# A change to a kernel

A Trainium2 kernel in raw Bass. Each change is traced through the code before it is run; then its result is given, and at the end why.

## The inputs

From the reference program:

~~~python
D_MODEL = 1024
BATCH = 1
SEQ = 512
DEPTH = 2
GRID_W = 64
CTX_LEN = 256
HEAD_DIM = 64
N_HEADS_A = 8
N_KV_A = 2
N_HEADS_B = 8
N_KV_B = 2
BRANCH_WIDTH = 512
CONV_K = 3
WINDOW = 128
Q_BLOCK = 128
N_BRANCH = 3
N_EXPERTS = 16
EXPERT_HIDDEN = 1024
CAPACITY_FACTOR = 2
ROPE_BASE = 10000.0
EPS = 1e-6
NEG_INF = -1e30
KV_A = N_KV_A * HEAD_DIM
KV_B = N_KV_B * HEAD_DIM
KV_END = 2 * KV_A + 2 * KV_B
OFF_QA = KV_END
OFF_QB = OFF_QA + N_HEADS_A * HEAD_DIM
OFF_CONV = OFF_QB + N_HEADS_B * HEAD_DIM
OFF_GATE = OFF_CONV + 3 * BRANCH_WIDTH
PROJ_WIDTH = OFF_GATE + N_BRANCH * D_MODEL
DEPTH_2 = 1
A_HEAD_DIM = 64
A_HEADS_PER_GROUP = 4
A_GROUPS = ((128, 1), (512, 4), (2048, 16))
A_HEADS = A_HEADS_PER_GROUP * len(A_GROUPS)
A_WIDTH = A_HEADS * A_HEAD_DIM
A_OUT = A_HEADS_PER_GROUP * A_HEAD_DIM
A_ROT_DIM = A_HEAD_DIM // 4
A_ROPE_THETA = 500000.0
B_HEADS = 8
B_NOPE = 64
B_ROPE = 32
B_QK = B_NOPE + B_ROPE
B_V = 64
B_Q_RANK = 512
B_KV_RANK = 256
B_ROPE_THETA = 10000.0
def setup_inputs(seed=0):
    out = dict(first_inputs(seed))
    for name, value in second_inputs(seed + 1).items():
        if name != "x":
            out[name + "_2"] = value
    return out
def setup_inputs(seed=0):
    import zlib
    import numpy as np
    out = dict(_drawn_inputs(seed))
    spreads = {}
    factors = {'g_mix': 3.532,
     'g_ffn': 4.627,
     'qg_a': 8.0,
     'kg_a': 8.0,
     'qg_b': 8.0,
     'kg_b': 8.0,
     'sink_b': 8.0,
     'b_gate_2': 64.0,
     'mla_q_norm_2': 22.68,
     'norm_mix_pre_2': 6.072,
     'mla_kv_norm_2': 8.0,
     'w_o_a_2': 3.127,
     'norm_mix_post_2': 8.0,
     'norm_mlp_pre_2': 8.0,
     'norm_mlp_post_2': 21.702}
    for name, (base, spread) in spreads.items():
        noise = np.random.default_rng([zlib.crc32(name.encode()), seed]).standard_normal(out[name].shape)
        drawn = base * np.exp(spread * noise) if base else spread * noise
        out[name] = __import__('jax').numpy.asarray(drawn.astype(out[name].dtype))
    for name, factor in factors.items():
        out[name] = (out[name] * factor).astype(out[name].dtype)
    return out
~~~

## The kernel

This version passes the check below. Parts that the changes do not touch are left out, as marked.

~~~python
from contextlib import ExitStack
import numpy as np
import concourse.bass as bass
from concourse import mybir
F32 = mybir.dt.float32
BF16 = mybir.dt.bfloat16
F32R = mybir.dt.float32r
U32 = mybir.dt.uint32
ALU = mybir.AluOpType
ACT = mybir.ActivationFunctionType
AX = mybir.AxisListType.X
D = 1024
# ... lines 13 to 15 left out
KD = 8
# ... lines 17 to 58 left out
    at, off = {}, 0
    for n, a in parts.items():
        at[n] = (off, a.shape[1])
# ... lines 62 to 71 left out
    def up(self, stage, *name):
        self.n += 1
        assert self.settled or (stage, name) not in self.value
        self.value[stage, name] = self.n
        return self.sem, 1
    def at(self, stage, *name):
        return self.sem, self.value[stage, name] if self.settled else 1
class Banks:
    def __init__(self, tiles):
        self.tiles, self.of, self.held = tiles, {}, {}
# ... lines 82 to 84 left out
    def take(self, key, *freed):
        tile, when = self.queue.pop(0)
        self.queue.append((tile, freed))
        self.of[key] = tile
        return tile, when
    def in_order(self):
        at = {id(tile): n for n, tile in enumerate(self.tiles)}
        self.queue.sort(key=lambda x: at[id(x[0])])
    def hold(self, key, *freed):
        tile, when = self.queue.pop(0)
        self.held[key] = (tile, freed)
        self.of[key] = tile
# ... lines 97 to 100 left out
    def then_inc(self, sem, by):
        return self
    def wait_ge(self, sem, value):
        return self
    def matmul(self, *a, **k):
        return self
# ... lines 107 to 112 left out
    def wait_ge(self, sem, value):
        if self.counts.get(id(sem), 0) < value:
            self.counts[id(sem)] = value
            self.e.wait_ge(sem, value)
# ... lines 117 to 132 left out
        self.tensor_copy, self.tensor_reduce, self.reciprocal = e.tensor_copy, e.tensor_reduce, e.reciprocal
        self.max, self.match_replace, self.memset, self.stream_shuffle = e.max, e.match_replace, e.memset, e.stream_shuffle
        self.max_index, self.transpose = e.max_index, e.transpose
class Weights:
    def __init__(self, key, slots):
        self.key, self.slots = key, slots
        self.pieces, self.units, self.n, self.unit, self.plain, self.heads = [], [], 0, {}, {}, set()
    def split(self, name, cols, *pieces):
        first, size = self.n, 0
        for srcs, many in pieces:
# ... lines 143 to 145 left out
        self.unit[name] = len(self.units)
# ... lines 147 to 152 left out
class Slots:
    def __init__(self, aps, sems, once=0, first=None):
        self.aps, self.sems, self.count, self.n, self.turn = aps, sems, [0] * len(sems), 0, len(aps) - once
        self.first = first or range(len(aps))
# ... lines 157 to 175 left out
def build(nc, I, cst, cmask, crope, at, out):
    ctx = ExitStack()
    with ctx:
        def sb(name, cols, dt=F32):
            return ctx.enter_context(nc.sbuf_tensor(name, [128, cols], dt))
        def sem(name):
            return ctx.enter_context(nc.semaphore(name))
        arena_at = -(-nc.sbuf_base // 32) * 32
        arena = sb("arena", 4 * 6144)
        AR = lambda a, n: arena[:, a:a + n]
        XT = AR(0, 6144).rearrange("p (k t) -> p k t", k=KD)
        R1, R2 = 12288, 18432
        tmp_at = -(-nc.sbuf_base // 32) * 32
        tmp = sb("tmp", 5632)
        C = sb("consts", cst.shape[1])
        K = lambda n: C[:, at[n][0]:at[n][0] + at[n][1]]
        MB = sb("maskb", NMASK, BF16)
        ones = sb("ones", 128)
        PT = sb("PT", 256)
        mod = sb("mod", 2 * 96)
# ... lines 196 to 198 left out
        eps = sb("eps", 1)
        wr = sb("wr", 256)
        sm = sb("sm", 64)
        aff = sb("aff", 192)
        ring = sb("ring", KEPT * SLOT)
        rows = tmp[:, 4864:5120]
        whole = ctx.enter_context(nc.psum_tensor("ps", [128, 4096], F32))
        bank = Banks([whole[:, 1024 * i:1024 * i + 1024] for i in range(4)])
# ... lines 207 to 209 left out
        s_c, s_m, s_x, s_r, s_out, s_rows, s_sk, s_cr = (
            sem(n) for n in ("s_c", "s_m", "s_x", "s_r", "s_out", "s_rows", "s_sk", "s_cr"))
# ... lines 212 to 215 left out
        s_hs = sem("s_hs")
# ... lines 217 to 225 left out
        p_pt, p_xt, p_mod, p_modt, dn, p_bo, p_n, a_hd, a_sc, a_tr, a_pv, p_br, p_rt, p_xs, e_in, e_tr, e_dn, e_cb, p_out = signals(
            "p_pt", "p_xt", "p_mod", "p_modt", "dn", "p_bo", "p_n", "a_hd", "a_sc", "a_tr", "a_pv", "p_br", "p_rt", "p_xs",
            "e_in", "e_tr", "e_dn", "e_cb", "p_out")
        c_st, c_mod, hi, c_xh, c_ev, c_sq, c_ln, c_ex, n_sq, n_ln, n_rs, a_ex, a_pt, a_rb, g_sg, r_act, c_xs, e_si, e_y, c_out = signals(
            "c_st", "c_mod", "hi", "c_xh", "c_ev", "c_sq", "c_ln", "c_ex", "n_sq", "n_ln", "n_rs", "a_ex", "a_pt", "a_rb", "g_sg",
            "r_act", "c_xs", "e_si", "e_y", "c_out")
        d_st, d_mod, d_md, lo, d_y, d_xl, d_sw, d_z, d_s, d_o, d_cv, a_rm, a_ng, a_su, a_rc, a_tl, a_ov, d_wg, d_xo, r_dve, e_hb, e_ht, e_st, d_lz, d_ff, d_an, d_out = signals(
            "d_st", "d_mod", "d_md", "lo", "d_y", "d_xl", "d_sw", "d_z", "d_s", "d_o", "d_cv", "a_rm", "a_ng", "a_su", "a_rc", "a_tl", "a_ov",
            "d_wg", "d_xo", "r_dve", "e_hb", "e_ht", "e_st", "d_lz", "d_ff", "d_an", "d_out")
        l_rc, l_na, l_ma, l_an = signals("l_rc", "l_na", "l_ma", "l_an")
# ... lines 236 to 245 left out
        def select_memory(l):
# ... lines 247 to 251 left out
            m.rows = m.stack.enter_context(nc.sbuf_tensor(f"rows{l}", [128, 1024 * n], F32))[:, :].rearrange("p (c d) -> p c d", c=n)
            return m
        def expert_memory(l):
            m = Mem()
            m.stack = ctx.enter_context(ExitStack())
            if l:
                m.hbuf = AR(10240, 2048)
                m.stack.enter_context(nc.sbuf_tensor("early1", [128, EARLY[1] * SLOT], F32))
# ... lines 260 to 264 left out
            m.stack.enter_context(nc.sbuf_tensor("apart", [128, 512], F32))
# ... lines 266 to 273 left out
        with nc.sbuf_tensor("ada", [128, 12288], F32) as ada:
# ... lines 275 to 291 left out
        QUERIES, MERGED1, RING1, EARLY1, CONVOLVED, HALF_MERGED, VALUES, STRIPS = (0, 1), 2, (3, 4, 5), range(6, 12), (12, 13), 14, 15, 16
        identb = MB[:, MI:MI + 128]
        ident = K("ident")
# ... lines 295 to 297 left out
        modv = mod[:, :].rearrange("p (l j w) -> p l j w", l=2, w=2)
        A1v = A1[:, :].rearrange("p (l m k w) -> p l m k w", l=2, m=2, w=2)
        MR0 = TR = tmp[:, 3840:4352]
        ACC = [tmp[:, 4352 + 512 * i:4864 + 512 * i] for i in (0, 1)]
        RS = tmp[:, 5376:5632].rearrange("p (s q w b) -> p s q w b", s=2, q=4, w=2)
# ... lines 303 to 305 left out
        sqr = [tmp[:, i * 768:(i + 1) * 768] for i in range(2)]
        rst = tmp[:, 1536:2304]
        raw2 = [tmp[:, 2304 + i * 768:3072 + i * 768] for i in range(2)]
        work = [tmp[:, i * 768:(i + 1) * 768] for i in range(5)]
        stat = [sm[:, 8 * i:8 * i + 8] for i in range(8)]
        xload = AR(R1, 6144).rearrange("p (c d) -> p c d", c=6)
        QO = AR(6144, 6144).rearrange("p (c t) -> p c t", c=8)
        MG = AR(R1, 6144).rearrange("p (c t) -> p c t", c=8)
        OC = AR(R2, 3072).rearrange("p (c t) -> p c t", c=4)
        KT = AR(R2 + 3072, 1536).rearrange("p (c t) -> p c t", c=2)
        VT = AR(R2 + 4608, 1536).rearrange("p (c d) -> p c d", c=6)
        XS0 = AR(R1, 3072).rearrange("p (b k c) -> p b k c", b=4, k=8)
        XS1 = AR(R1, 4096).rearrange("p (b k c) -> p b k c", b=4, k=8)
# ... lines 319 to 322 left out
        qol, ocl, brh = (nc.alloc_sbuf_tensor_at(n, [128, c], F32R, offset=arena_at + 4 * o)[:, :].rearrange("p (c t) -> p c t", t=T0)
                         for n, o, c in (("qol", 6144, 6144), ("ocl", R2, 3072), ("brh", R2 + 3072, 3072)))
        GX = gx[:, :].rearrange("p (g t) -> p g t", g=8)
        YX = [[[y[:, 1024 * j:1024 * j + 1024] for j in (0, 1)] for y in ys] for ys in ((y0, y1), (y2, y3))]
        LISTS = [[AR(R2 + 768 * i, 768) for i in range(4)], [AR(10240 + 512 * i, 512) for i in range(4)]]
        affT = aff[:, 0:96].rearrange("p (t e) -> p t e", t=6)
        TAKE, PICK = aff[:, 96:112].bitcast(U32), aff[:, 112:144]
# ... lines 330 to 335 stand in the diff
               **{(0, k): ADA_L[:, 1024 * (k - 3):1024 * (k - 3) + 1024] for k in range(3, 8)},
               **{(1, k): AR(6144 + 1024 * k, 1024) for k in range(6)},
               **{(1, k): ADA_H[:, 3072 + 1024 * (k - 6):3072 + 1024 * (k - 6) + 1024] for k in (6, 7)}}
        ORDER = {0: [(0, k) for k in range(5)], 1: [(0, k) for k in range(5, 8)] + [(1, k) for k in range(6)], 2: [(1, 6), (1, 7)]}
        PARTS = ((0,), (1,))
        def ada_columns(h, k):
# ... lines 342 to 350 left out
        def spread(groups, slots):
            tasks = iter([(g, c) for g in groups for c in range(5)])
            return {slot: [x for _, x in zip(range(many), tasks)] for slot, many in slots}
# ... lines 354 to 454 left out
        for i, of in enumerate(ES[1].sems):
# ... lines 456 to 463 left out
        def halves_of(X, u):
            first, last, cols, size = X.units[u]
# ... lines 466 to 468 left out
        def split_pieces(X, u):
            first, last = X.units[u][:2]
# ... lines 471 to 480 left out
        def act_high(e, X, u, only=None):
# ... lines 482 to 484 left out
            for q, (s, srcs, many, kind, what, arrived) in split_pieces(X, u)[slice(None) if only is None else slice(only, only + 1)]:
# ... lines 486 to 489 left out
                e.activation(in_heads(X, u, m.WH[:, o:o + many]), heads_of(X, u, halves.aps[s], many), ACT.Copy).then_inc(*hi.up(X.key, q))
        def dve_low(e, X, u, only=None):
# ... lines 492 to 499 left out
        def sp_dense(e, X, before, between={}):
# ... lines 501 to 509 left out
        def pe_linear3(e, X, name, M, T, key, *freed, low=None):
# ... lines 511 to 523 left out
            i.then_inc(*dn.up(X.key, u))
        def pe_values3(e, X, name, chunks, low, key, *freed, behind=None):
# ... lines 526 to 534 left out
            first = X.units[u][0]
            for k in range(KD):
                if k % 4 == 0:
                    e.wait_ge(*lo.at(X.key, first + k // 4))
# ... lines 539 to 544 left out
                if k == 3:
                    i.then_inc(*dn.up(X.key, u, "half"))
                if behind and k < KD - 1:
                    behind(k)
            i.then_inc(*dn.up(X.key, u))
        def aside(t, c):
            return t[:, 2 * c:2 * c + 2, 512:768]
        def act_aside(e, X, what, src, c):
            m = MD[int(X.key[1])]
            e.activation(aside(m.XH, c), src[:, c, 0:NX].rearrange("p (h t) -> p h t", h=2), ACT.Copy).then_inc(*c_xh.up(X.key, what, c))
# ... lines 555 to 559 left out
        def pe_aside(e, X, name, what, M, kn, o, last, key, *freed):
# ... lines 561 to 572 left out
            if last:
                i.then_inc(*dn.up(X.key, u))
            else:
                i.then_inc(*p_br.up(X.key, "aside", name, o))
        def pe_mod(e, part, ks):
# ... lines 578 to 589 left out
            if ks[-1] == KD - 1:
                i.then_inc(*p_mod.up("mod", part))
        def act_mod(e, part):
            e.wait_ge(*p_mod.at("mod", part))
            for h in PARTS[part]:
                e.activation(MR0[:, 256 * h:256 * h + 256], bank.of["mod"][:, 512 * h:512 * h + 256], ACT.Copy).then_inc(*c_mod.up("mod", h))
        def pe_modt(e, part):
            ps = bank.of["mod"]
            for h in PARTS[part]:
                e.wait_ge(*c_mod.at("mod", h))
# ... lines 600 to 602 left out
                i.then_inc(*p_modt.up("mod", 0, h))
            if part == len(PARTS) - 1:
                bank.back("mod")
        def dve_mod(e, part):
            for h in PARTS[part]:
                e.wait_ge(*p_modt.at("mod", 0, h))
# ... lines 609 to 618 left out
        def dve_gain(e, pair, many=2):
# ... lines 620 to 635 left out
                        e.tensor_scalar(ACC[w], src, csv[:, 0, w:w + 1], None, ALU.mult).then_inc(*d_md.up("mod", g, k, w))
# ... lines 637 to 651 left out
        def pe_fold(e, pair):
# ... lines 653 to 658 left out
            sums = RS[:, pair % 2, :, 0:many].rearrange("p q w (k g) -> p g q w k", g=4)
# ... lines 660 to 670 left out
            e.tensor_tensor(o, ps, b.unsqueeze(3).broadcast_to([128, 4, 4, many]), ALU.add).then_inc(*d_mod.up("mod", pair, 1))
            if n2 != 1:
                dve_gain(e, pair, many)
        def act_square(e, stage, k, src, T, bufs, total=None, seen=lambda t: t):
# ... lines 675 to 696 left out
        def act_square_tail(e, stage, k, many, src, T, bufs, total, seen=lambda t: t):
# ... lines 698 to 724 left out
        def pe_total(e, stage, kn, T, total, last):
            pe_norm_take(e, stage)
            ps = bank.of["norm", stage]
            e.wait_ge(*l_na.at(stage, kn - 2))
            for a, b in segs(T):
                e.matmul(ps[:, a:b], ones[:, :], total[:, a:b], start=True, stop=False)
            e.wait_ge(*n_sq.at(stage, kn - 1))
            for a, b in segs(T):
                i = e.matmul(ps[:, a:b], ones[:, :], last[:, a:b], start=False, stop=True)
            i.then_inc(*p_n.up(stage, kn - 1))
        def act_rstd(e, stage, kn, T, n):
            r = rst[:, 0:T]
            e.wait_ge(*p_n.at(stage, kn - 1))
            e.activation(r, bank.of["norm", stage][:, 0:T], ACT.Ln, bias=eps[:, 0:1], scale=1.0 / n).then_inc(*n_ln.up(stage))
            e.wait_ge(*n_ln.at(stage))
            e.activation(r, r, ACT.Exp, scale=-0.5).then_inc(*n_rs.up(stage))
# ... lines 741 to 797 left out
            e.tensor_copy(PT[:, 0:128], bank.of["bias"][:, 0:128]).then_inc(*d_st.up("st", "bias"))
# ... lines 799 to 814 left out
                e.tensor_copy(PT[:, 128:256], bank.of["rows"][:, 0:128]).then_inc(*d_st.up("st", "PT"))
        def dve_masks(e):
            e.wait_ge(s_sink, 16)
            e.tensor_scalar(less[:, :], sink[:, :], -1.0, None, ALU.mult).then_inc(*d_st.up("st", "less"))
            e.wait_ge(s_m, 16)
            e.tensor_copy(MB[:, :], AR(R2, NMASK)).then_inc(*d_st.up("st", "mask"))
# ... lines 821 to 865 left out
        def act_split_mod(e, l, k):
            m, X = MD[l], WX[l]
            for w, (a, b) in enumerate(segs(T0)):
                e.wait_ge(*d_y.at(X.key, k, w))
                e.activation(m.XH[:, k, a:b], raw2[k % 2][:, a:b], ACT.Identity,
                             bias=mcol(l, 0, k, w)).then_inc(*c_xh.up(X.key, "mod", k, w))
# ... lines 872 to 919 left out
        def dve_rope(e, stage, n, T, M, sin, dst, lo_, normed, swap=SWAP16):
# ... lines 921 to 1069 left out
        def dve_soft(e, A, i):
# ... lines 1071 to 1077 left out
            if s["sink"] is None:
                e.tensor_scalar(ng, mx, -s["scale"], None, ALU.mult).then_inc(*a_ng.up(A.stage, i))
            else:
                f = lambda t: t if s["U"] == 2 else t.rearrange("p (g b) -> p g b", g=2)
                less, sk = s["sink"]
                e.scalar_tensor_tensor(out=f(ng), in0=f(mx), scalar=-s["scale"], in1=less, op0=ALU.mult, op1=ALU.min).then_inc(*a_ng.up(A.stage, i))
                e.wait_ge(*a_ng.at(A.stage, i))
                e.tensor_tensor(f(A.small(i, 3)), f(ng), sk, ALU.add).then_inc(*a_ng.up(A.stage, i, "sink"))
        def act_soft(e, A, i):
# ... lines 1087 to 1094 left out
            if s["sink"] is not None:
                e.wait_ge(*a_ng.at(A.stage, i, "sink"))
                e.activation(A.small(i, 3), A.small(i, 3), ACT.Exp).then_inc(*a_ex.up(A.stage, i, "sink"))
        def dve_sums(e, A, i):
# ... lines 1099 to 1103 left out
            e.reciprocal(A.small(i, 0), A.small(i, 2)).then_inc(*a_rc.up(A.stage, i))
# ... lines 1105 to 1117 left out
        def act_turn(e, A, i):
# ... lines 1119 to 1123 left out
            e.activation(dst, src, ACT.Copy).then_inc(*a_pt.up(A.stage, i))
# ... lines 1125 to 1134 left out
        def pe_product(e, A, g):
            pv = A.groups[g]["pv"]
            first = A.ends[g - 1] + 1 if g else 0
# ... lines 1138 to 1153 left out
        def act_product(e, A, g):
# ... lines 1155 to 1157 left out
            e.activation(whole_product, turned.of[A.stage, "o", g], ACT.Copy).then_inc(*a_rb.up(A.stage, g))
# ... lines 1159 to 1293 left out
        def act_branch0(e, br, c):
            e.activation(brh[:, c, :], branch_source(br)[:, c, :], ACT.Copy).then_inc(*c_xh.up("x0", br, c))
# ... lines 1296 to 1299 left out
        def pe_branch0(e, br, d, dd, freed):
# ... lines 1301 to 1313 left out
            if dd:
                i.then_inc(*dn.up("x0", u))
            else:
                i.then_inc(*p_br.up("x0", "aside", ("b", br, d), 0))
        def branched(l, br, d):
            if d % 2:
                return dn.at(f"x{l}", WX[l].unit["b", br, d])
            return p_br.at(f"x{l}", "aside", ("b", br, d + 1), 0)
        def pe_merge(e, l):
# ... lines 1323 to 1334 left out
                                continue
                            pe_aside(e, X, ("b", br, d), br, 128, 4, 128 * dd, dd, (X.key, "b", br, d - 1 + dd),
                                     d_wg.at(X.key, t - 1 + dd))
            for d in range(KD):
                pe_linear3(e, X, ("o", d), 128, T, (X.key, "o", d), d_xo.at(X.key, d), low=(lambda k: d_xl.at(X.key, "out", k)) if d == 0 else None)
                if ("o", d) in FOLDS[l]:
# ... lines 1341 to 1347 stand in the diff
            if 0 in blocks:
                ps, when = bank.hold((f"e{l}", "lgp"), r_dve.at(f"e{l}", "lgp"))
                for w in when:
                    e.wait_ge(*w)
                e.wait_ge(*r_dve.at(f"e{l}", "wr"))
            ps = bank.of[f"e{l}", "lgp"]
            e.wait_ge(*d_xo.at(WX[l].key, blocks[-1]))
            for k in blocks:
                for w, (a, b) in enumerate(segs(T)):
                    o = 128 * w + 16 * k
                    i = e.matmul(ps[32 * (k % 4):32 * (k % 4) + 32, a:b], RW[:, o:o + 32], XT[:, k, a:b],
                                 start=k < 4, stop=k > 3, skip_group_check=True)
            if 7 in blocks:
                i.then_inc(*p_rt.up(f"e{l}", "lgp"))
                bank.back((f"e{l}", "lgp"))
        def act_merge(e, l):
            X = WX[l]
            T = T0 if l == 0 else NX
            for br in range(3):
                if br:
                    e.wait_ge(*dn.at(X.key, X.unit["b", br - 1, 7]))
# ... lines 1369 to 1373 left out
                for d in range(KD):
                    t = 8 * br + d
                    act_high(e, X, X.unit["g", br, d] + 1)
                    e.wait_ge(*dn.at(X.key, X.unit["g", br, d]))
# ... lines 1378 to 1382 left out
            e.wait_ge(*dn.at(X.key, X.unit["g", 2, 7]))
            for d in range(KD):
                e.wait_ge(*(l_ma.at(X.key, 16 + d)))
                e.activation(MD[l].XH[:, d, 0:T], MG[:, d, 0:T], ACT.Copy).then_inc(*c_xh.up(X.key, "out", d))
            for d in range(KD):
                act_high(e, X, X.unit["o", d] + 1)
                if d:
                    e.wait_ge(*d_xo.at(X.key, d - 1))
# ... lines 1391 to 1397 stand in the diff
            def weigh(br, d):
                t = 8 * br + d
                g = work[t % 5][:, 0:T]
                e.wait_ge(*g_sg.at(X.key, t))
                e.wait_ge(*branched(l, br, d))
# ... lines 1403 to 1431 left out
            e.wait_ge(s_r, 32)
            e.wait_ge(*dn.at(X.key, X.unit["b", 2, 7]))
            e.memset(RW[:, 128 * many:128 * many + 16], 0.0).then_inc(*r_dve.up(f"e{l}", "wr0"))
            e.wait_ge(*d_mod.at("mod", 3 * l + 2, "A"))
            for w in range(many):
                e.tensor_tensor(RW[:, 128 * w:128 * w + 128].rearrange("p (k e) -> p k e", e=16), wrv[:, l],
                                A1v[:, l, 1, :, w:w + 1].broadcast_to([128, 8, 16]), ALU.mult).then_inc(
                                    *r_dve.up(f"e{l}", *(("wr",) if w == many - 1 else ("wr", w))))
            for d in range(KD):
                dve_low(e, X, X.unit["o", d] + 1)
                e.wait_ge(*dn.at(X.key, X.unit["o", d]))
                for w, (a, b) in enumerate(segs(T)):
                    e.scalar_tensor_tensor(out=XT[:, d, a:b], in0=bank.of[X.key, "o", d][:, a:b], scalar=mcol(l, 2, d, w), in1=XT[:, d, a:b],
                                           op0=ALU.mult, op1=ALU.add).then_inc(*d_xo.up(X.key, *((d,) if b == T else (d, "x"))))
                for task in TASKS[l].get(("o", d), []):
# ... lines 1447 to 1452 stand in the diff
            for br in (1, 2):
                for d in range(KD):
                    t = 8 * br + d
                    e.wait_ge(*d_wg.at(X.key, t))
                    if br == 2:
                        e.wait_ge(*l_ma.at(X.key, t - 8))
                    e.tensor_tensor(MG[:, d, 0:T], MG[:, d, 0:T], work[t % 5][:, 0:T], ALU.add).then_inc(*l_ma.up(X.key, t))
            for k in range(1, KD - 1):
                pool_square(e, f"f{l}", k, T, sqr, tmp[:, 2304:3072])
        def choice(l):
            ntc = 6 - 2 * l
            sides = [(0, 512, 64, 0, 4)] + ([] if l else [(512, 768, 32, 4, 6)])
            return f"e{l}", T0 if l == 0 else NX, ntc, sides
        def pe_choice(e, l):
            st, T, ntc, sides = choice(l)
            L_, (BEST, FOUND, INDEX) = LISTS[l], FOUNDS[l]
            m = ME[l]
            def rows(c):
                ps, when = bank.take((st, "h2", c), r_act.at(st, "h2", c))
                for w in when:
                    e.wait_ge(*w)
# ... lines 1474 to 1504 stand in the diff
            e.wait_ge(*r_dve.at(st, "mu"))
            for a, b, cap, c0, c1 in sides:
                r = 8 * c0
                for j in range((c1 - c0) // 2):
# ... lines 1509 to 1516 stand in the diff
            e.wait_ge(*r_dve.at(st, "index"))
            if l == 0:
                e.matmul(ps[0:64, 0:16], INDEX[0:16, :], ident[0:16, 0:16], start=True, stop=True, skip_group_check=True)
            for n, of in enumerate((INDEX, BEST)):
                for j in (0, 1):
                    i = e.matmul(ps[64 * j:64 * j + 64, 16 + 8 * n:24 + 8 * n], of[0:16, :], ident[0:16, j:16:2],
                                 start=n == 0 and (l == 1 or j == 1), stop=True, skip_group_check=True)
            if l == 0:
                e.matmul(ps[64:96, 512:528], INDEX[32:48, 0:32], ident[32:48, 32:48], start=True, stop=True, skip_group_check=True)
                for n, of in enumerate((INDEX, BEST)):
                    for h in (0, 1):
                        for x in (0, 1):
                            r = 64 * h + 32 * x
                            i = e.matmul(ps[r:r + 32, 528 + 8 * n:536 + 8 * n], of[32:48, 0:32], ident[32:48, 32 + x:48:2],
                                         start=n == 0 and r != 64, stop=True, skip_group_check=True)
            i.then_inc(*p_rt.up(st, "ix"))
# ... lines 1533 to 1540 left out
        def pe_rows(e, l, n, half=0):
# ... lines 1542 to 1553 left out
            for j in range(4 if l else 8):
                if l:
                    i = e.transpose(tile[:, 128 * j:128 * j + 128], block_of(1, MO[1].taken[:, n % 4], 4 * half + j), ident)
                else:
                    i = e.transpose(tile[:, 128 * j:128 * j + 96], block_of(0, MO[0].taken[0:96, n % 2], j), ident[0:96, 0:96])
            i.then_inc(*p_xs.up(st, n, half))
        def act_rows(e, l, n, half=0):
# ... lines 1561 to 1567 left out
            for k in range(4 * half, 4 * half + 4) if l else range(KD):
                if l:
                    e.activation(XS1[:, n % 4, k], tile[:, 128 * (k % 4):128 * (k % 4) + 128], ACT.Identity, bias=RS1[:, 8 + k:9 + k],
                                 scale=RS1[:, k:k + 1]).then_inc(*c_xs.up(st, n, k))
                    continue
                for w, (a, b) in enumerate(((0, 64), (64, 96))):
                    e.activation(XS0[:, n % 4, k, a:b], tile[:, 128 * k + a:128 * k + b], ACT.Identity, bias=mcol(0, 3, k, w),
                                 scale=A1v[:, 0, 1, k, w:w + 1]).then_inc(*c_xs.up(st, n, *((k,) if w else (k, "x"))))
        def act_choice(e, l):
            st, T, ntc, sides = choice(l)
            m = ME[l]
# ... lines 1579 to 1590 stand in the diff
                e.wait_ge(*r_act.at(st, "h2", c))
                e.dma_start(h2d[l][128 * c:128 * c + 128, :], ME[l].rows[:, c]).then_inc(s_hs, 16)
        def dve_choice(e, l):
            st, T, ntc, sides = choice(l)
# ... lines 1595 to 1616 stand in the diff
                e.tensor_tensor(af[:, 4:6], lg[:, 4:6], wide_st[:, 4:6], ALU.subtract).then_inc(*r_dve.up(st, "af"))
                e.memset(L_[3][32:64, 0:192], 0.0).then_inc(*r_dve.up(st, "lists"))
            e.wait_ge(*r_dve.at(st, "af"))
            e.wait_ge(*r_act.at(st, "ex"))
            e.tensor_reduce(s1, af, AX, ALU.add).then_inc(*r_dve.up(st, "su"))
            e.wait_ge(*r_dve.at(st, "su"))
            e.reciprocal(s1, s1).then_inc(*r_dve.up(st, "over"))
            e.wait_ge(*r_dve.at(st, "over"))
            e.tensor_tensor(af, af, wide_st, ALU.mult).then_inc(*r_dve.up(st, "mu"))
            E, W0, W1, _ = L_
# ... lines 1627 to 1629 left out
            e.wait_ge(*p_rt.at(st, "E"))
            for a, b, cap, c0, c1 in sides:
                r = 8 * c0
                e.tensor_copy(E[r:r + 32, 0:(b - a) // 2], bank.of[st, "E"][r:r + 32, 0:(b - a) // 2]).then_inc(
                    *r_dve.up(st, *(("E",) if c1 == ntc else ("E", "x"))))
# ... lines 1635 to 1652 left out
            e.stream_shuffle(other[0:p, :], L_[3][0:p, 0:128], [(i + 16) % 32 for i in range(32)]).then_inc(*r_dve.up(st, "other"))
            e.wait_ge(*r_dve.at(st, "other"))
            for a, b, cap, c0, c1 in reversed(sides):
                name = () if c0 == 0 else ("c",)
                rows = slice(8 * c0, 8 * c0 + 16)
# ... lines 1658 to 1668 left out
            e.wait_ge(*p_rt.at(st, "ix"))
            ps = bank.of[st, "ix"]
            if l == 0:
                e.tensor_copy(TAKE[0:64, :], ps[0:64, 0:16]).then_inc(*r_dve.up(st, "take", "x"))
                e.tensor_scalar(TAKE[64:96, :], ps[64:96, 512:528], float(NX), None, ALU.add).then_inc(*r_dve.up(st, "take"))
                e.tensor_copy(PICK[:, 16:32], ps[:, 528:544]).then_inc(*r_dve.up(st, "pick", "c"))
            else:
                e.tensor_copy(TAKE[:, 0:8], ps[:, 16:24]).then_inc(*r_dve.up(st, "take"))
# ... lines 1677 to 1716 left out
        def dve_gates(e, l):
# ... lines 1718 to 1725 left out
            e.wait_ge(s_hs, 96)
# ... lines 1727 to 1799 left out
        def act_turned(e):
            for k in range(KD):
                e.wait_ge(*d_xo.at("e1", 0, k))
                e.activation(XT[:, k, 0:512], TURN[k % 2], ACT.Copy).then_inc(*c_xs.up("e1", "turned", k))
# ... lines 1804 to 1925 left out
        def act_outer(e, l, p):
# ... lines 1927 to 1930 left out
            if l == 0:
                for h in (0, 1):
                    r = ctx_rows(p, h)
                    e.activation(YC[p // 2 % 2][0][r, 512 * h:512 * h + 512], pc[r, :], ACT.Copy,
                                 scale=PICK[r, 24 + p:25 + p]).then_inc(*e_y.up(st, p, "c", h))
# ... lines 1936 to 2049 left out
        gain, ssq, scale, over = tmp[:, 4096:5120], sm[:, 0:6], sm[:, 8:12], sm[:, 24:28]
# ... lines 2051 to 2112 left out
        def pe_second(e):
# ... lines 2114 to 2192 left out
            def down(f, c, ns):
                wh, wl = halves_of(X2, X2.unit["f2", f])
                ps = bank.of["acc", c]
                for p, (h, w) in enumerate(((x2.XH, wh), (x2.XH, wl), (x2.XL, wh))):
                    for n in ns:
                        i = e.matmul(ps[:, n:n + 512], ff_part(h, f)[c], w[:, 0, n:n + 512], start=f == 0 and p == 0, stop=f == 31 and p == 2,
                                     skip_group_check=True)
# ... lines 2200 to 2228 left out
        def act_second(e):
# ... lines 2230 to 2271 left out
            for hp in range(4):
# ... lines 2273 to 2275 left out
                e.activation(KH[64:96, hp, :], KP[64:96, 0, :], ACT.Copy).then_inc(*c_ev.up("x2", "kp", hp))
            for c in range(4):
                e.wait_ge(*(p_br.at("x2", "vh", c) if c < 3 else p_br.at("x2", "ukv")))
                e.activation(VH[:, c, :], bank.of["x2", "vh", c][:, 0:512], ACT.Copy).then_inc(*c_ev.up("x2", "vh", c))
                e.activation(KH[64:96, 4 + c, :], KP[64:96, 0, :], ACT.Copy).then_inc(*c_ev.up("x2", "kp", 4 + c))
# ... lines 2281 to 2283 left out
            for br in (0, 1):
                if br:
                    e.wait_ge(*dn.at("x2", X2.unit["b", 0, 7]))
# ... lines 2287 to 2289 left out
                for d in range(KD):
                    t = 8 * br + d
                    act_high(e, X2, X2.unit["g", br, d] + 1)
                    e.wait_ge(*dn.at("x2", X2.unit["g", br, d]))
                    if t > 4:
                        e.wait_ge(*(d_wg.at("x2", t - 5) if t < 13 else l_ma.at("x2", t - 5)))
                    e.activation(work[t % 5][:, 0:NX], bank.of["x2", "g", t][:, 0:NX], ACT.Sigmoid, bias=colB(48 + t)).then_inc(*g_sg.up("x2", t))
                    if d % n == n - 1:
                        act_high(e, X2, X2.unit["b", br, d] + 1)
            e.wait_ge(*dn.at("x2", X2.unit["g", 1, 7]))
            for d in range(KD):
                e.wait_ge(*l_ma.at("x2", 8 + d))
                e.activation(x2.XH[:, d, 0:NX], MX[:, d, :], ACT.Copy).then_inc(*c_xh.up("out", d))
# ... lines 2303 to 2314 left out
            e.dma_start(gain, I["norm_mlp_post_2"].rearrange("(o n) -> o n", o=1).broadcast_to([128, D])).then_inc(s_sk, 16)
            act_split_gain(e, "ffgain")
            def ahead(f):
                e.wait_ge(*d_ff.at("ff", f))
                if f > 9:
                    e.wait_ge(*dn.at("x2", X2.unit["f2", f - 8]))
                elif f > 1:
                    e.wait_ge(*dn.at("x2", X2.unit["f1", 31]))
                e.activation(ff_tile(x2.XH, f), halved(FF[:, f, :], f), ACT.Copy).then_inc(*c_xh.up("ff", f))
            for f in range(32):
                act_high(e, X2, X2.unit["f1", f] + 1)
                e.wait_ge(*dn.at("x2", X2.unit["f1", f]))
# ... lines 2327 to 2329 left out
                if f == 0:
                    e.wait_ge(*p_out.at("back", 3))
                    e.activation(BACK[3], quarters(bank.of["back", 3]), ACT.Copy).then_inc(*c_out.up("fin", "back", 3))
# ... lines 2333 to 2338 left out
            e.activation(sm[:, 16:17], eps[:, 0:1], ACT.Sqrt, bias=eps[:, 0:1]).then_inc(*n_ln.up("set"))
            for c in range(3):
                e.wait_ge(*p_out.at("acc", c))
                e.activation(SQ[c], quarters(bank.of["acc", c]), ACT.Square, accum_out=ssq[:, c:c + 1]).then_inc(*n_sq.up("ne", c))
                e.wait_ge(*n_sq.at("ne", c))
                e.activation(scale[:, c:c + 1], ssq[:, c:c + 1], ACT.Sqrt, bias=eps[:, 0:1], scale=1.0 / D).then_inc(*n_ln.up("ne", c))
            for n in (0, 512):
                e.wait_ge(*p_out.at("acc", 3, n))
                e.activation(SQ[3][:, n // 256:n // 256 + 2], quarters(bank.of["acc", 3])[:, n // 256:n // 256 + 2], ACT.Square,
                             accum_out=ssq[:, 3 + n // 512:4 + n // 512]).then_inc(*n_sq.up("ne", 3, n))
                if n == 0:
                    e.wait_ge(*n_sq.at("ne", 3, 0))
                    e.activation(ssq[:, 5:6], ssq[:, 3:4], ACT.Identity, bias=eps[:, 0:1], scale=1.0 / D).then_inc(*n_ln.up("ne", 3, 0))
            e.wait_ge(*n_ln.at("ne", 3, 0))
            e.wait_ge(*n_sq.at("ne", 3, 512))
            e.activation(scale[:, 3:4], ssq[:, 4:5], ACT.Sqrt, bias=ssq[:, 5:6], scale=1.0 / D).then_inc(*n_ln.up("ne", 3))
        def dve_norm(e, stage, dst, kn, base):
            e.wait_ge(*n_rs.at(stage))
# ... lines 2357 to 2359 left out
        def dve_add_normed(e, sig, stage, src, base):
# ... lines 2361 to 2363 left out
            e.wait_ge(*n_rs.at(stage[0]))
# ... lines 2365 to 2373 left out
        def dve_second(e):
# ... lines 2375 to 2377 left out
            e.wait_ge(*n_rs.at("n2"))
# ... lines 2379 to 2405 left out
            for br in (0, 1):
# ... lines 2407 to 2409 left out
                for d in range(KD):
# ... lines 2411 to 2416 left out
                    for dd in range(d - n + 1, d + 1):
# ... lines 2418 to 2420 left out
                        e.wait_ge(*(dn.at("x2", X2.unit["b", br, d]) if dd == d else p_br.at("x2", "aside", ("b", br, d), 128 * (dd - d + n - 1))))
# ... lines 2422 to 2424 left out
            for d in range(KD):
                dve_low(e, X2, X2.unit["o", d] + 1)
                e.wait_ge(*dn.at("x2", X2.unit["o", d]))
# ... lines 2428 to 2432 left out
            e.wait_ge(*n_rs.at("nf"))
# ... lines 2434 to 2451 left out
            def inverse(c):
                e.wait_ge(*n_ln.at("ne", c))
                e.reciprocal(over[:, c:c + 1], scale[:, c:c + 1]).then_inc(*d_out.up("fin", "over", c))
                e.wait_ge(*d_out.at("fin", "over", c))
            part = lambda t, n: t[:, n // 256:n // 256 + 2]
            def gained(c):
                e.wait_ge(*n_sq.at("ne", c))
                e.tensor_tensor(OUT[c], quarters(bank.of["acc", c]), quarters(gain), ALU.mult).then_inc(*d_out.up("fin", "y", c))
            def gained_half(n):
                e.wait_ge(*n_sq.at("ne", 3, n))
# ... lines 2462 to 2537 left out
        def sp_experts(e, l):
            X = WX[l]
            last = {}
            for p, x in enumerate(X.pieces):
# ... lines 2542 to 2545 left out
                e.wait_ge(*free_of(X, last[2 * s + 1]))
            if l:
                e.wait_ge(*d_xl.at("x1", "out", KD - 1))
                sp_expert(e, l, MERGED1)
                sp_expert(e, l, HALF_MERGED)
# ... lines 2551 to 2565 stand in the diff
                    sp_expert(e, l, n)
            user = {x[0]: x[4] for name, x in EL[l][:used]}
            for n in range(used, len(EL[l])):
                s, freed = EL[l][n][1][0], EL[l][n][1][4]
                e.wait_ge(*user[s][0].at(*user[s][1:]))
                sp_expert(e, l, n)
# ... lines 2572 to 2589 left out
        def sp_program(e):
            sp_start(e)
            def mods_first(e, s):
# ... lines 2593 to 2596 left out
                if s == 5:
                    e.dma_start(AR(R2, NMASK), cmask).then_inc(s_m, 16)
                    for l in (0, 1):
                        e.dma_start(wrv[:, l], I["w_router"][l].rearrange("(k p) e -> p k e", p=128)).then_inc(s_r, 16)
# ... lines 2601 to 2610 left out
            first = lambda X, name: next(p for p, x in enumerate(X.pieces) if x[3:5] == ("split", X.units[X.unit[name]][0]))
# ... lines 2612 to 2614 left out
            def ropes(e):
                e.wait_ge(*d_xo.at("e1", 7, KD - 1))
                e.dma_start(AR(Z, 2048), crope[:, 0:2048]).then_inc(s_cr, 16)
# ... lines 2618 to 2660 left out
    c, at, masks, rope = constants()
# ... lines 2662 to 2669 left out
~~~

## The check

Each version is built for the chip and then run in the instruction-level simulator with its race detector on. The run must end, and the outputs must be finite and agree with the reference within bounds. A version can fail by a data race, a semaphore race, a deadlock, NaN or inf, wrong values, a read of memory that it has not written, or a refusal by the build. The simulator fills memory that was never written with NaN and refuses most reads of bytes that still belong to an earlier tile.

## Change 1, to the kernel above

~~~diff
--- before.py
+++ after.py
@@ -330,6 +330,7 @@
         FOUNDS = [(t[3][0:64, 0:64], t[3][0:64, 128:192].bitcast(U32), t[3][0:64, 64:128]) for t in LISTS]
         wrv = wr[:, :].rearrange("p (l k e) -> p l k e", l=2, k=8)
         ROUTES = AR(R2 + 3072, 272), tmp[:, 4864:5008]
+        BIAS_ROW = AR(R2 + 3440, 16), tmp[:, 5072:5088]
         RC = sm[:, 40:46]
         RS1 = sm[:, 48:64]
         ADA = {**{(0, k): ADA_H[:, 1024 * k:1024 * k + 1024] for k in range(3)},
@@ -1341,7 +1342,17 @@
                     pe_fold(e, FOLDS[l]["o", d])
                 if d == 5:
                     pe_router(e, l, range(4))
-            pe_total(e, f"f{l}", KD, T, tmp[:, 2304:3072], sqr[0])
+                    pe_bias_row(e, l)
+        def pe_bias_row(e, l):
+            st, many = f"e{l}", 2 - l
+            ps, when = bank.take((st, "bias row"), r_dve.at(st, "bias row"))
+            for w in when:
+                e.wait_ge(*w)
+            e.wait_ge(s_r, 32)
+            e.wait_ge(*d_mod.at("mod", 3 * l + 1, 1))
+            for k in range(KD):
+                i = e.matmul(ps[0:many, 0:16], modv[:, l, 24 + k, 0:many], wrv[:, l, k], start=k == 0, stop=k == KD - 1)
+            i.then_inc(*p_rt.up(st, "bias row"))
         def pe_router(e, l, blocks):
             RW = ROUTES[l]
             T = T0 if l == 0 else NX
@@ -1391,7 +1402,9 @@
                     act_square(e, f"f{l}", d - 1, XT[:, d - 1, 0:T], T, sqr, tmp[:, 2304:3072])
             e.wait_ge(*d_xo.at(X.key, KD - 1))
             act_square(e, f"f{l}", KD - 1, XT[:, KD - 1, 0:T], T, sqr, tmp[:, 2304:3072])
-            act_rstd(e, f"f{l}", KD, T, D)
+            columns = RC[:, 0:T // 128]
+            e.wait_ge(*p_n.at(f"f{l}", KD - 1))
+            e.activation(columns, bank.of[f"e{l}", "lg"][:, 512:512 + T // 128], ACT.Sqrt, bias=eps[:, 0:1], scale=1.0 / D).then_inc(*n_ln.up(f"f{l}"))
         def dve_merge(e, l):
             X = WX[l]
             T = T0 if l == 0 else NX
@@ -1447,6 +1460,9 @@
                     dve_mod_part(e, X, *task)
                 if ("o", d - 1) in FOLDS[l]:
                     dve_fold(e, FOLDS[l]["o", d - 1])
+                if d == 6:
+                    e.wait_ge(*p_rt.at(f"e{l}", "bias row"))
+                    e.tensor_copy(BIAS_ROW[l][0:many], bank.of[f"e{l}", "bias row"][0:many, 0:16]).then_inc(*r_dve.up(f"e{l}", "bias row"))
         def pool_merge(e, l):
             X = WX[l]
             T = T0 if l == 0 else NX
@@ -1474,31 +1490,30 @@
                 for k in range(KD):
                     i = e.transpose(ps[:, k * 128:(k + 1) * 128], XT[:, k, c * 128:(c + 1) * 128], ident)
                 i.then_inc(*p_rt.up(st, "h2", c))
-            pe_router(e, l, range(4, KD))
-            rows(0)
-            lg, when = bank.take((st, "lg"), r_dve.at(st, "af"))
+            lg, when = bank.take((st, "lg"), r_dve.at(st, "logits"))
             for w in when:
                 e.wait_ge(*w)
-            for k in range(KD):
-                for a, b, cap, c0, c1 in sides:
-                    e.matmul(lg[:, 16 * c0:16 * c1].rearrange("p (c e) -> p c e", e=16), modv[:, l, 24 + k, c0 // 4:c0 // 4 + 1].broadcast_to([128, 128]),
-                             wrv[:, l, k].unsqueeze(1).broadcast_to([128, c1 - c0, 16]), start=k == 0 and c0 == 0, stop=False,
-                             skip_group_check=True)
-            e.wait_ge(*n_rs.at(f"f{l}"))
-            for c in range(ntc):
-                i = e.matmul(lg[:, 512 + c:513 + c], rst[:, 128 * c:128 * c + 128], ident[:, 0:1], start=c == 0, stop=True, skip_group_check=True)
-            for n, of in enumerate((A1v[:, 1, 1, :, 0], modv[:, 1, 24:32, 0]) if l else ()):
-                for j in (0, 1):
-                    for h in (0, 1):
-                        o = 520 + 8 * n + j
-                        i = e.matmul(lg[64 * h:64 * h + 64, o:o + 7:2], ident[:, j:128:2], of[:, h:8:2], start=False, stop=True,
-                                     skip_group_check=True)
-            i.then_inc(*p_rt.up(st, "rc"))
+            def sums(src, first):
+                for c in range(ntc):
+                    i = e.matmul(lg[:, 512 + c:513 + c], src[:, 128 * c:128 * c + 128], ones[:, 0:1], start=first and c == 0, stop=not first,
+                                 skip_group_check=True)
+                return i
+            e.wait_ge(*l_na.at(f"f{l}", KD - 2))
+            sums(tmp[:, 2304:3072], True)
+            pe_router(e, l, range(4, KD))
+            e.wait_ge(*n_sq.at(f"f{l}", KD - 1))
+            sums(sqr[0], False).then_inc(*p_n.up(f"f{l}", KD - 1))
+            e.wait_ge(*r_dve.at(st, "bias row"))
+            for w, (a, b, cap, c0, c1) in enumerate(sides):
+                e.matmul(lg[:, 128 + 16 * c0:128 + 16 * c1].rearrange("p (c e) -> p c e", e=16), ident[0:2 - l, w:w + 1].broadcast_to([2 - l, 128]),
+                         BIAS_ROW[l][0:2 - l].unsqueeze(1).broadcast_to([2 - l, c1 - c0, 16]), start=w == 0, stop=True, skip_group_check=True)
             e.wait_ge(*r_dve.at(st, "lgp"))
             for c in range(ntc):
                 i = e.matmul(lg[:, 16 * c:16 * c + 16], L_[1][:, 128 * c:128 * c + 128], K("fold")[:, 0:16], start=False, stop=True, skip_group_check=True)
             i.then_inc(*p_rt.up(st, "lg"))
+            rows(0)
             rows(1)
+            rows(2)
             ps, when = bank.take((st, "E"), r_dve.at(st, "E"))
             for w in when:
                 e.wait_ge(*w)
@@ -1509,8 +1524,19 @@
                     o = 16 * c0 + 32 * j
                     i = e.matmul(ps[r:r + 32, 128 * j:128 * j + 128], aff[:, o:o + 32], ident, start=j == 0, stop=True, skip_group_check=True)
             i.then_inc(*p_rt.up(st, "E"))
-            for c in range(2, ntc):
+            for c in range(3, ntc):
                 rows(c)
+            if l:
+                ps, when = bank.take((st, "rows"), r_act.at(st, "rows"))
+                for w in when:
+                    e.wait_ge(*w)
+                for n, of in enumerate((A1v[:, 1, 1, :, 0], modv[:, 1, 24:32, 0])):
+                    for j in (0, 1):
+                        for h in (0, 1):
+                            o = 8 * n + j
+                            i = e.matmul(ps[64 * h:64 * h + 64, o:o + 7:2], ident[:, j:128:2], of[:, h:8:2], start=n == 0 and j == 0, stop=True,
+                                         skip_group_check=True)
+                i.then_inc(*p_rt.up(st, "rows"))
             ps, when = bank.take((st, "ix"), r_dve.at(st, "pick"))
             for w in when:
                 e.wait_ge(*w)
@@ -1579,12 +1605,16 @@
             def rows(c):
                 e.wait_ge(*p_rt.at(st, "h2", c))
                 e.activation(m.rows[:, c], bank.of[st, "h2", c][:, :], ACT.Copy, scale=RC[:, c:c + 1]).then_inc(*r_act.up(st, "h2", c))
+            e.activation(sm[:, 16:17], eps[:, 0:1], ACT.Exp).then_inc(*r_act.up(st, "set"))
             e.wait_ge(*r_dve.at(st, "rc"))
             rows(0)
             e.wait_ge(*r_dve.at(st, "af"))
             e.activation(aff[:, 0:16 * ntc], aff[:, 0:16 * ntc], ACT.Exp).then_inc(*r_act.up(st, "ex"))
             for c in range(1, ntc):
                 rows(c)
+            if l:
+                e.wait_ge(*p_rt.at(st, "rows"))
+                e.activation(RS1, bank.of[st, "rows"][:, 0:16], ACT.Copy).then_inc(*r_act.up(st, "rows"))
         def pool_choice(e, l):
             st, T, ntc, sides = choice(l)
             for c in range(ntc):
@@ -1595,22 +1625,26 @@
             L_, (BEST, FOUND, INDEX) = LISTS[l], FOUNDS[l]
             m = ME[l]
             n = 16 * ntc
-            e.wait_ge(*n_rs.at(f"f{l}"))
             e.wait_ge(*p_rt.at(st, "lgp"))
-            e.tensor_tensor(L_[1][:, 0:T], bank.of[st, "lgp"][:, 0:T], rst[:, 0:T], ALU.mult).then_inc(*r_dve.up(st, "lgp"))
-            e.wait_ge(*p_rt.at(st, "rc"))
-            e.tensor_copy(RC[:, 0:ntc], bank.of[st, "lg"][:, 512:512 + ntc]).then_inc(*r_dve.up(st, "rc"))
-            if l:
-                e.tensor_copy(RS1, bank.of[st, "lg"][:, 520:536]).then_inc(*r_dve.up(st, "rows"))
+            e.tensor_copy(L_[1][:, 0:T], bank.of[st, "lgp"][:, 0:T]).then_inc(*r_dve.up(st, "lgp"))
             s1 = sm[:, 32:32 + ntc]
-            lg = bank.of[st, "lg"][:, 0:n].rearrange("p (t e) -> p t e", e=16)
+            logits = L_[0][:, 256:256 + n]
+            lg = logits.rearrange("p (t e) -> p t e", e=16)
             af = affT[:, 0:ntc, :]
             wide_st = s1.unsqueeze(2).broadcast_to([128, ntc, 16])
+            e.wait_ge(*n_ln.at(f"f{l}"))
+            e.reciprocal(RC[:, 0:ntc], RC[:, 0:ntc]).then_inc(*r_dve.up(st, "rc"))
+            e.wait_ge(*r_dve.at(st, "rc"))
             e.wait_ge(*p_rt.at(st, "lg"))
+            e.tensor_tensor(lg, bank.of[st, "lg"][:, 0:n].rearrange("p (t e) -> p t e", e=16),
+                            RC[:, 0:ntc].unsqueeze(2).broadcast_to([128, ntc, 16]), ALU.mult).then_inc(*r_dve.up(st, "scaled"))
+            e.wait_ge(*r_dve.at(st, "scaled"))
+            e.tensor_tensor(logits, logits, bank.of[st, "lg"][:, 128:128 + n], ALU.add).then_inc(*r_dve.up(st, "logits"))
+            e.wait_ge(*r_dve.at(st, "logits"))
             e.tensor_reduce(s1, lg, AX, ALU.max).then_inc(*r_dve.up(st, "mx"))
             e.wait_ge(*r_dve.at(st, "mx"))
             paired = lambda t, how: t.rearrange(f"p ({how} e) -> p a b e", a=2, b=2)
-            e.tensor_tensor(paired(aff[:, 0:64], "b a"), paired(bank.of[st, "lg"][:, 0:64], "a b"),
+            e.tensor_tensor(paired(aff[:, 0:64], "b a"), paired(logits[:, 0:64], "a b"),
                             s1[:, 0:4].rearrange("p (a b) -> p a b", a=2).unsqueeze(3).broadcast_to([128, 2, 2, 16]),
                             ALU.subtract).then_inc(*r_dve.up(st, *(("af",) if l else ("af", "x"))))
             if l == 0:
@@ -2551,15 +2585,17 @@
                 for s in range(KEPT):
                     ring(s)
                     sp_expert(e, l, RING1[s])
-                e.wait_ge(*p_n.at(f"f{l}", KD - 1))
-                for n in EARLY1:
+                e.wait_ge(*dn.at(X.key, X.unit["o", KD - 1]))
+                for n, stored in zip(EARLY1, (0, 16, 48)):
+                    if stored:
+                        e.wait_ge(s_hs, 96 + stored)
                     sp_expert(e, l, n)
             else:
                 for n in range(used):
                     if n < KEPT:
                         ring(n)
                     elif n < KEPT + EARLY[l]:
-                        e.wait_ge(*p_n.at(f"f{l}", KD - 1))
+                        e.wait_ge(*dn.at(X.key, X.unit["o", KD - 1]))
                     else:
                         e.wait_ge(*p_rt.at(f"e{l}", "ix"))
                         e.wait_ge(s_g[1], 16)
~~~

### Trace

1. The hunks in order:
- `BIAS_ROW` is new: arena columns R2+3440..3455 for l=0 and tmp 5072..5087 for l=1.
- `pe_merge` drops `pe_total` and adds `pe_bias_row` after d=5, with a PSUM tile "bias row", `p_rt`, `s_r` and `d_mod`.
- `act_merge` drops `act_rstd` and writes a Sqrt into RC, sm 40..45, signalling `n_ln`.
- `dve_merge` copies the bias row out at d=6.
- `pe_choice` puts norm sums in lg columns 512.., bias in 128.., logits in 0... It reorders the row transposes and adds a "rows" tile for l=1.
- `act_choice` adds a dummy Exp into sm[16] and an RS1 copy.
- `dve_choice` scales the logits into `L_[0][:, 256:256+n]`.
- `sp_experts` changes the gates of the early loads and zips `EARLY1` with three `s_hs` thresholds.

2. Do the `BIAS_ROW` bytes overlap something live? For l=0, `ROUTES` ends at R2+3344, LISTS[0] ends at R2+3072, and brh covers R2+3072..6143. The DVE has already passed `e.wait_ge(*dn.at(X.key, X.unit["b", 2, 7]))` before the "o" loop, so the brh matmuls are over. For l=1, 5072 lies past ROUTES (5008) and inside ACC[1]. ROUTES[1] also lies inside ACC[1]; the hidden fold lines decide whether that buffer is active for l=1. No printed line shows a clash.

3. Bias-row arithmetic. lhsT is `modv[:, l, 24 + k, 0:many]`, shape [128, many]; rhs is [128, 16]; the output is [many, 16]. k=0 starts and k=7 stops. The PE waits on `s_r` 32, which is both loads in full, and on `d_mod` for pair 3l+1, which is also what gate columns 16..23 need at o 0. At d=6 the DVE waits for a PE signal issued after d=5, so no cycle forms. Its `r_dve` "bias row" comes before the "lgp" signal. Closed.

4. Are the PSUM start flags right in lg? A tile has 1024 fp32 columns, two 2 KiB banks. First `sums` call, c=0: start=True clears the second bank. c=1..5 (l=0) find clear bits and overwrite. The second call adds with start=False. The first bank is cleared by the bias matmul w=0; w=1 writes columns 192..223. Column groups 16c (0..95) find clear bits and overwrite. The Trainium skill's page on PSUM gives exactly this rule: `first_mm` clears the bank's bits, and a later write overwrites where a bit is clear. K is 2-l for the bias matmul, and `ident[0:2-l, w:w+1]` selects row w. The values are right.

5. Does ACT collide with PE on the lg tile? ACT reads columns 512.. after `p_n`, while PE writes columns 0..223, a different bank. The tile is released by "logits", which follows "rc", which waited for `n_ln`. The ACT read is therefore done before reuse.

6. Tile rotation for l=1, taking A for lg: [B, C, A], and lgp returns D. h2 0 takes B, h2 1 takes C, h2 2 takes A (waits "logits"), E takes D, h2 3 takes B (waits h2 0), rows takes C (waits h2 1), ix takes A (waits h2 2). "logits" needs only PE work issued before `rows(0)`. h2 1 needs "af", which does not depend on E. No cycle.

7. Removed signals. `p_rt` "rc" and `r_dve` "rows" are gone. `act_rows` reads RS1 as scale and bias, and RS1 is now written by ACT itself with `r_act` "rows". By step 6 the tile that this signal frees stands third in the queue after ix. The waits at 1561 to 1567 are left out, so whether the first `act_rows` is ordered behind the copy cannot be settled. The Trainium skill warns that a ScalarE accumulator output used as the next op's scale operand is read stale without a semaphore. This stays a possible race.

8. DVE scaling. RC is written by ACT, reciprocated after `n_ln`, and "rc" is waited on before use. The products land in `L_[0]` 256..351 for l=0 and 256..319 for l=1, while E fills only columns 0..255. Then "scaled" and "logits" are each waited on. One PSUM input per instruction. Logits equal rstd times the product plus bias, as before.

9. The last hunk, thresholds first. `pool_choice` issues one store per chunk, each `.then_inc(s_hs, 16)`, waiting only for `r_act` "h2". Layer 0 makes 6 × 16 = 96; layer 1 adds 64. The SP now waits for 112 and 144. Can 112 be met by mixed increments? The loop does not wait for store 0 before issuing store 1, and the Trainium skill's DMA page says two DMAs sharing a semaphore can fill each other's count. This is a real weakness. Whether the detector treats stores from one queue as ordered is not shown.

10. The same hunk, the loop count. `EARLY1` is set by
`... = (0, 1), 2, (3, 4, 5), range(6, 12), (12, 13), 14, 15, 16`
so it holds 6, 7, 8, 9, 10, 11. The old loop ran `for n in EARLY1: sp_expert(e, l, n)`, six loads. The new loop is `for n, stored in zip(EARLY1, (0, 16, 48)):`. Trip 1: n=6, stored=0, no wait. Trip 2: n=7, wait 112. Trip 3: n=8, wait 144. Then zip ends. Loads 9, 10 and 11 are not issued here.

11. Are 9..11 issued elsewhere? The other printed loads name MERGED1, HALF_MERGED and RING1. The final loop is `for n in range(used, len(EL[l]))`, beginning past the early ones. Lines 2551 and following are partly hidden, but the passing code issued 9..11 in this loop, and a second issue elsewhere would have doubled them. Their arrival increments are therefore missing. The matching consumer waits are in left-out lines, but the kernel synchronises each load by slot semaphores, so a consumer of piece 9 waits for a count that never comes. Later loads wait for `user[s][0]`, a release those consumers would give, so the SP stops too.

12. Weighing. Arithmetic, bank flags and tile rotation close. Two possible faults remain: the shared `s_hs` thresholds, reached earlier in time, and the RS1 read on ACT. The missing three loads follow from printed constants on every schedule, and nothing else supplies them. The forecast is a hang in layer 1's experts, with a semaphore race at the 112 or 144 wait as the main alternative.

Verdict before the run: it deadlocks (chance of passing: 12 in 100).

### Result

The version failed with a semaphore race.

~~~text
SemaphoreRace: SP (I-25810) waits for semaphore $136 s_hs >= 112, which can be met by Pool (I-24764) (incremented it to 112) and also by Pool (I-24768) (incremented it to 144): on hardware the wait may pass after either.
~~~

## Trying a fix

Step 9 found it: SP's s_hs >= 112 counts layer 1's store 0 (I-24764), but I-24768, raising it to 144, is unordered against it. Pool must await each completion before the next store. Also mended: step 10's dropped loads and step 7's unguarded RS1.

~~~diff
--- before.py
+++ after.py
@@ -1616,8 +1616,11 @@
                 e.wait_ge(*p_rt.at(st, "rows"))
                 e.activation(RS1, bank.of[st, "rows"][:, 0:16], ACT.Copy).then_inc(*r_act.up(st, "rows"))
+                e.wait_ge(*r_act.at(st, "rows"))
         def pool_choice(e, l):
             st, T, ntc, sides = choice(l)
             for c in range(ntc):
                 e.wait_ge(*r_act.at(st, "h2", c))
+                if l and c:
+                    e.wait_ge(s_hs, 96 + 16 * c)
                 e.dma_start(h2d[l][128 * c:128 * c + 128, :], ME[l].rows[:, c]).then_inc(s_hs, 16)
         def dve_choice(e, l):
@@ -2587,5 +2590,5 @@
                     sp_expert(e, l, RING1[s])
                 e.wait_ge(*dn.at(X.key, X.unit["o", KD - 1]))
-                for n, stored in zip(EARLY1, (0, 16, 48)):
+                for n, stored in zip(EARLY1, (0, 16, 48, 48, 48, 48)):
                     if stored:
                         e.wait_ge(s_hs, 96 + stored)
~~~

Store 1 now follows Pool's wait for 112 and store 3 follows its wait for 144, so every increment that an SP wait does not count comes after those it does. Layer 0 is unchanged. The stores need no early load, so the new waits close no cycle. All six loads are issued again, and RS1 is complete before ACT goes on. A hidden overlap exposed by the earlier gate on "o" 7 is the remaining risk. Chance of passing: 72 in 100.

The patched version passed the check.

The pass confirms that the patched order satisfies the race detector (no chip run was made). The patch cures the fault but orders too much: "Pool must await each completion before the next store" is false, since only stores 1 and 3 need a wait, and layer 1's stores lose their overlap. The restored loads were not tested alone. "Unguarded RS1" guesses at left-out lines, so that wait may be unneeded.

## Why change 1 failed

An increment that a wait does not count is safe when ordered after the wait or after the counted increments; here it was neither. As step 9 says, DMAs that share a semaphore can fill each other's count. Before the change, the printed `e.wait_ge(s_hs, 96)` asked for layer 0's full total. Early passing is real on a chip, but harm is doubtful: the earlier kernel issued these loads without waiting on `s_hs`.

The trace in hindsight. Step 9 left open "Whether the detector treats stores from one queue as ordered", although the DMA page it cited says that nothing orders DMAs across the 16 engines, over which one store may be spread. Step 12 noted that this fault is "reached earlier in time" and still put it second. SP must pass the wait for 112 before load 7, while the suspected hang needs consumers of loads 9 to 11, so the printed order already favoured the semaphore race.

Steps 10 and 11 hold as far as the print goes: `EARLY1` is `range(6, 12)` and the three-entry tuple ends the loop after load 8. The hang that step 11 infers rests on consumer waits in left-out lines, and the run stopped at the semaphore race, so it was not seen. The patched version's tuple has six entries, so it lacks this fault.

Step 3 fits the print: `mod` holds 48 columns per layer and the fold's output, `[128, 4, 4, many]`, is 16 of them, so pair 3l+1 is columns 16..31, which hold both the gate columns 16..23 and the columns 24..31 that the bias row reads.

To carry over. When a change adds a wait for at least a count, check that each increment that the wait does not count is ordered after the wait, or after the increments that it does count. If one is ordered after neither, and the wait can also be met by it in place of a counted one, forecast the semaphore race ahead of any hang that lies beyond that wait.
